# A change to a kernel

A Trainium2 kernel in raw Bass. Each change is traced through the code before it is run; then its result is given, and at the end why.

## The inputs

From the reference program:

~~~python
D_MODEL = 1024
BATCH = 1
SEQ = 256
DEPTH = 2
N_HEADS = 8
N_KV_HEADS = 2
HEAD_DIM = 64
GQA_GROUP = N_HEADS // N_KV_HEADS
WINDOW = 128
ATTN_BLOCK = WINDOW
Q_DIM = N_HEADS * HEAD_DIM
KV_DIM = N_KV_HEADS * HEAD_DIM
N_BUCKETS = 32
MAX_DISTANCE = 128
POOL_WINDOWS = (2, 4, 8, 16)
POOL_GROUPS = 4
POOL_GROUP_DIM = 128
POOL_DIM = POOL_GROUPS * POOL_GROUP_DIM
GMLP_CHUNK = 128
GMLP_GROUPS = 4
GMLP_DIM = 512
GMLP_GROUP_DIM = GMLP_DIM // GMLP_GROUPS
N_BRANCHES = 3
GATE_DIM = N_BRANCHES * D_MODEL
SPLIT_POINTS = (Q_DIM, Q_DIM + KV_DIM, Q_DIM + 2 * KV_DIM, Q_DIM + 2 * KV_DIM + POOL_DIM, Q_DIM + 2 * KV_DIM + POOL_DIM + GMLP_DIM, Q_DIM + 2 * KV_DIM + POOL_DIM + 2 * GMLP_DIM)
IN_DIM = Q_DIM + 2 * KV_DIM + POOL_DIM + 2 * GMLP_DIM + GATE_DIM
PEER_HEADS = 8
N_KEYS = 128
N_EXPERTS = N_KEYS * N_KEYS
PEER_TOPK = 16
PEER_QDIM = 256
PEER_HALF = PEER_QDIM // 2
PEER_BLOCK = 128
EPS = 1e-6
NEG_INF = -1e30
kernel_name = "hybrid_gated_swa_pool_gmlp_peer"
def setup_inputs(seed: int = 0) -> dict:
    key = jax.random.key(seed)
    ks = jax.random.split(key, 24)
    f32 = jnp.float32
    L, D = DEPTH, D_MODEL
    def nrm(k, shape, scale):
        return jax.random.normal(k, shape, f32) * scale
    return {
        "x": nrm(ks[0], (BATCH, SEQ, D), 1.0),
        "rel_bias": nrm(ks[1], (N_BUCKETS, N_HEADS), 0.5),
        "final_gain": 1.0 + nrm(ks[2], (D,), 0.02),
        "attn_norm_gain": 1.0 + nrm(ks[3], (L, D), 0.02),
        "w_in": nrm(ks[4], (L, D, IN_DIM), D ** -0.5),
        "b_gate": nrm(ks[5], (L, GATE_DIM), 0.02),
        "attn_sinks": nrm(ks[6], (L, N_HEADS), 0.5),
        "w_pool": nrm(ks[7], (L, POOL_GROUPS, POOL_GROUP_DIM, POOL_GROUP_DIM), POOL_GROUP_DIM ** -0.5),
        "pool_scale": 1.0 + nrm(ks[8], (L, POOL_DIM), 0.02),
        "gmlp_v_gain": 1.0 + nrm(ks[9], (L, GMLP_DIM), 0.02),
        "w_spatial": nrm(ks[10], (L, GMLP_GROUPS, GMLP_CHUNK, GMLP_CHUNK), GMLP_CHUNK ** -0.5),
        "b_spatial": 1.0 + nrm(ks[11], (L, GMLP_GROUPS, GMLP_CHUNK), 0.02),
        "w_branch_a": nrm(ks[12], (L, Q_DIM, D), Q_DIM ** -0.5),
        "w_branch_b": nrm(ks[13], (L, POOL_DIM, D), POOL_DIM ** -0.5),
        "w_branch_c": nrm(ks[14], (L, GMLP_DIM, D), GMLP_DIM ** -0.5),
        "w_out": nrm(ks[15], (L, D, D), D ** -0.5),
        "ffn_norm_gain": 1.0 + nrm(ks[16], (L, D), 0.02),
        "peer_w_query": nrm(ks[17], (L, D, PEER_HEADS * PEER_QDIM), D ** -0.5),
        "peer_sub_keys1": nrm(ks[18], (L, N_KEYS, PEER_HALF), PEER_HALF ** -0.5),
        "peer_sub_keys2": nrm(ks[19], (L, N_KEYS, PEER_HALF), PEER_HALF ** -0.5),
        "peer_expert_u": nrm(ks[20], (L, N_EXPERTS, D), D ** -0.5),
        "peer_expert_v": nrm(ks[21], (L, N_EXPERTS, D), PEER_HEADS ** -0.5),
    }
def setup_inputs(seed=0):
    import zlib
    import numpy as np
    out = dict(_drawn_inputs(seed))
    spreads = {}
    factors = {'final_gain': 2.777,
     'b_gate': 2.976,
     'attn_sinks': 4.851,
     'gmlp_v_gain': 3.179,
     'b_spatial': 2.674}
    for name, (base, spread) in spreads.items():
        noise = np.random.default_rng([zlib.crc32(name.encode()), seed]).standard_normal(out[name].shape)
        drawn = base * np.exp(spread * noise) if base else spread * noise
        out[name] = __import__('jax').numpy.asarray(drawn.astype(out[name].dtype))
    for name, factor in factors.items():
        out[name] = (out[name] * factor).astype(out[name].dtype)
    return out
~~~

## The kernel

This version passes the check below. Parts that the changes do not touch are left out, as marked.

~~~python
from contextlib import ExitStack
import numpy as np
import concourse.bass as bass
from concourse import mybir
F32 = mybir.dt.float32
F32R = mybir.dt.float32r
U32 = mybir.dt.uint32
ALU = mybir.AluOpType
ACT = mybir.ActivationFunctionType
AX = mybir.AxisListType
P = 128
D = 1024
KD = D // P
S = 256
TT = S // P
DEPTH = 2
HEADS, HD = 8, 64
QC = HEADS * HD // P
WINDOW = 128
BUCKETS, MAX_DIST = 32, 128
# ... lines 21 to 24 left out
PH, TOPK, NK = 8, 16, 128
HALF_N = 512
EPS = 1e-6
NEG = -1e30
# ... lines 29 to 36 stand in the diff
T_V = T_K + 1
T_PZ = T_V + 1
T_GU = T_PZ + GROUPS
T_GV = T_GU + GROUPS
T_MIX = T_GV + 4
MIX_HALF = BR * 6
T_WO = T_MIX + 2 * MIX_HALF
# ... lines 44 to 50 stand in the diff
T_HU = T_PU + PARKED
T_TU = T_HU + HELD
T_PV = T_TU + TAIL
T_MU = T_PV + EARLY
# ... lines 55 to 68 stand in the diff
C_WSP = C_WPOOL + GROUPS * P
C_AGAIN = C_WSP + GROUPS * P
C_FGAIN = C_AGAIN + KD
C_BGATE = C_FGAIN + KD
C_PSCALE = C_BGATE + BR * KD
# ... lines 74 to 78 left out
K_ID = 0
K_IOTA = K_ID + P
# ... lines 81 to 84 left out
K_END = K_OH + NDIST
PLAN = (
    [("h1T", "V")] * 4 + [("q", "A")] * 2 + [("kv", "A")] + [("lg0", "V")] * 2 + [("lg1", "V")] * 4
# ... lines 88 to 94 stand in the diff
NBANK = 8
NGV = sum(who == "V" for _, who in PLAN)
NGA = NG - NGV
# ... lines 98 to 110 left out
def program(nc, x_in, stream, consts_in, rel_in, fgain_in, out):
    ctx = ExitStack()
    with ctx:
        def sb(name, shape, dt=F32):
            return ctx.enter_context(nc.sbuf_tensor(name, shape, dt))
        def sem(name):
            return ctx.enter_context(nc.semaphore(name))
        area_base = -(-nc.sbuf_base // 32) * 32
        area = sb("area", [P, S * NK])
# ... lines 120 to 126 stand in the diff
        coef = sb("coef", [P, 2, 2, S], F32R)
# ... lines 128 to 133 stand in the diff
            a = used[0] if at is None else at
            if at is None:
                used[0] += n
# ... lines 137 to 147 left out
        gates_t = area[:, :].rearrange("p (e t) -> p e t", t=S)
# ... lines 149 to 182 left out
        row = part(TT, PH, 2, NK)
# ... lines 184 to 188 left out
        ca = part(TT, PH, TOPK, dt=U32)
        cb = part(TT, PH, TOPK, dt=U32)
        eq = part(PH, TOPK, TOPK)
# ... lines 192 to 211 stand in the diff
        ident = ids[:, K_ID:K_ID + P]
        iota = ids[:, K_IOTA:K_IOTA + P]
        cinv = maps[:, 0:GROUPS * S].rearrange("p (g t) -> p g t", g=GROUPS)
        tril = maps[:, GROUPS * S:]
        loaded = [sem(f"loaded{i}") for i in range(RING)]
        tiles_used = sem("tiles_used")
        x_loaded = sem("x_loaded")
# ... lines 219 to 229 left out
        lo_pool = sem("lo_pool")
        lo_vector = sem("lo_vector")
# ... lines 232 to 239 left out
        groups_done = sem("groups_done")
        taken_v = sem("taken_v")
        taken_a = sem("taken_a")
# ... lines 243 to 248 left out
        vhat_ready = sem("vhat_ready")
        gm_ready = sem("gm_ready")
        merged_ready = sem("merged_ready")
# ... lines 252 to 257 stand in the diff
        act_done = sem("act_done")
        held_stored = [sem(f"held_stored{i}") for i in range(2)]
        held_loaded = [sem(f"held_loaded{i}") for i in range(2)]
        product_ready = sem("product_ready")
        coef_hi = sem("coef_hi")
        coef_ready = sem("coef_ready")
        x_ready = sem("x_ready")
        fgain_loaded = sem("fgain_loaded")
# ... lines 266 to 272 stand in the diff
            sp.dma_start(x[:, :, :], x_in.rearrange("b (t p) d -> p (b t) d", p=P)).then_inc(x_loaded, 16)
            sp.dma_start(ids[:, :], consts_in[:, 0:2 * P]).then_inc(consts_loaded, 16)
            sp.dma_start(oh, consts_in[0:BUCKETS + 1, K_OH:K_END]).then_inc(rel_loaded, 16)
            sp.dma_start(relx[0:BUCKETS, :], rel_in).then_inc(rel_loaded, 16)
            def load(n, s, l):
                sp.dma_start(ring[:, s, :], stream[bass.ds(l * NT + n, 1)].rearrange("a p c -> (a p) c"))\
# ... lines 279 to 285 stand in the diff
                    load(s, s, l)
                sp.wait_ge(params_ready, l + 1)
                sp.dma_start(maps, consts_in[:, K_CINV:K_OH]).then_inc(maps_loaded, 16)
                for s in range(RING):
                    sp.wait_ge(lo_pool, l * LOP + (s + 2))
                    load(RING + s, s, l)
                sp.wait_ge(rel_written, 16)
                sp.dma_start(bias, bass.AP(scratch.tensor, P - 1, [[NDIST - 1, P], [P * NDIST, HEADS], [1, 2 * P]]))\
                    .then_inc(bias_loaded, 16)
                with sp.Fori(2, T_PU // RING + 1) as r:
                    for s in range(RING):
                        sp.wait_ge(lo_pool, l * LOP + r * RING + (s - RING + 2))
                        load(r * RING + s, s, l)
                def store(b, k):
                    sp.wait_ge(act_done, l * NK + b + 1)
                    sp.dma_start(held[bass.ds(b, 1)].rearrange("a p t -> (a p) t"), act[:, k, :])\
                        .then_inc(held_stored[k], 16)
                def load_behind(r, s):
                    sp.wait_ge(lo_pool, l * LOP + r * RING + (T_PU + s + 2))
# ... lines 305 to 309 left out
                with sp.Fori(1, PARKED // RING) as r:
                    for s in range(RING):
                        load_behind(r, s)
# ... lines 313 to 325 stand in the diff
                        reload(r * RING + s, s % 2)
                with sp.Fori(0, EARLY // RING - 1) as r:
                    for s in range(RING):
                        load_v(r, s, True)
                for s in range(RING):
# ... lines 331 to 346 stand in the diff
            for t in range(TT):
                sp.wait_ge(out_ready, t + 1)
                sp.dma_start(out.rearrange("b (t p) d -> p (b t) d", p=P)[:, t, :], x[:, t, :]).then_inc(out_written, 16)
            sp.wait_ge(out_written, 16 * TT)
        @block.gpsimd
        def _(pool):
            pool.memset(relx[BUCKETS:BUCKETS + 1, :], NEG).then_inc(rel_low, 1)
            pool.sem_inc(lo_pool, 1)
            pool.wait_ge(rel_low, 1)
            pool.wait_ge(rel_loaded, 32)
            pool.tensor_copy(relw.rearrange("p (h r) -> p h r", h=HEADS),
                             relx.unsqueeze(2).to_broadcast([BUCKETS + 1, HEADS, P // HEADS])).then_inc(rel_wide, 1)
            pool.wait_ge(rel_vector, 1)
            pool.wait_ge(loaded[RING - 1], 16)
            pool.dma_start(scratch.rearrange("h (r i) d -> (h r) i d", i=HEADS),
                           relv.unsqueeze(1).to_broadcast([P, HEADS, NDIST])).then_inc(rel_written, 16)
            pool.wait_ge(consts_loaded, 16)
            def subtract(s):
                pool.tensor_tensor(halves[:, s, 1, :], ring[:, s, :], halves[:, s, 0, :].bitcast(F32), ALU.subtract)\
                    .then_inc(lo_pool, 1)
# ... lines 367 to 373 stand in the diff
                low(3, 3, l)
                pool.wait_ge(maps_loaded, l * 16 + 16)
# ... lines 376 to 382 stand in the diff
                with pool.Fori(0, (MAIN - 1) // 2) as r:
                    low(r * 4 + (T_MU + 1), 1, l)
                    low(r * 4 + (T_MU + 3), 3, l)
                low(NT - 3, 1, l)
        @block.scalar
        def _(a):
            eps = stat[:, 15:16]
            one = stat[:, 12:13]
            def roots(base, wait):
                def squares(i):
                    wait(i)
                    hf, t = divmod(i, TT)
# ... lines 395 to 401 left out
                a.activation(stat[:, 0:2], stat[:, 0:2], ACT.Identity, bias=eps, scale=1.0 / D).then_inc(scal, 1)
                squares(3)
                a.wait_ge(scal, base + 5)
                for t in range(TT):
# ... lines 406 to 414 stand in the diff
                    a.wait_ge(loaded[s], l * (16 * NT // RING) + (n - s) * (16 // RING) + 16)
                    a.activation(halves[:, s, 0, :], ring[:, s, :], ACT.Copy).then_inc(hi_done, 1)
                def high_up_to(last):
                    while next_tile[0] <= last:
                        n = next_tile[0]
                        if n >= RING:
                            a.wait_ge(tiles_used, l * NT + (n - RING + 1))
                        high(n, n % RING)
                        next_tile[0] += 1
                def group(name):
                    while PLAN[g[0]][1] != "A":
                        g[0] += 1
                    assert PLAN[g[0]][0] == name, (PLAN[g[0]], name)
                    a.wait_ge(groups_done, l * NG + (g[0] + 1))
                    g[0] += 1
                    return bank[bank_of(g[0] - 1)]
# ... lines 431 to 436 left out
                roots(l * NSCAL, lambda i: a.wait_ge(x_ready, l * 4 + (i + 1)))
                for n in range(2):
                    a.wait_ge(loaded[n], l * (16 * NT // RING) + 16)
                    a.activation(par[:, n * TILE:(n + 1) * TILE], ring[:, n, :], ACT.Copy).then_inc(scal, 1)
                a.wait_ge(scal, l * NSCAL + 7)
                a.sem_inc(params_ready, 1)
# ... lines 443 to 477 left out
                for n in range(2):
                    b = group("pT0")
                    a.activation(pT0[:, 4 * n:4 * n + 4, :], b[:, :].rearrange("p (c t) -> p c t", c=4), ACT.Copy)\
                        .then_inc(taken_a, 1)
                for n in range(4):
                    b = group("pT1")
                    a.activation(pT1[:, 4 * n:4 * n + 4, :], b[:, :].rearrange("p (c t) -> p c t", c=4), ACT.Copy)\
                        .then_inc(taken_a, 1)
                for c in range(QC):
                    b = group("attn")
                    a.activation(attnT[0:HD, c, :], b[0:HD, 0:S], ACT.Copy)
                    a.activation(attnT[HD:P, c, :], b[HD:P, S:], ACT.Copy).then_inc(taken_a, 1)
                for hf in range(2):
                    for br in range(BR):
                        if 3 * hf + br >= 2:
                            a.wait_ge(taken_v, l * NGV + taken_before(first("gate") + 4 * (3 * hf + br - 1))[0])
                        for n in range(2):
                            high_up_to(T_MIX + 6 * (3 * hf + br) + 2 * n + 1 + 3)
                            b = group("gate")
                            for c in range(2):
                                col = C_BGATE + br * KD + hf * 4 + 2 * n + c
                                i = a.activation(sig[:, (3 * hf + br) % 2, 2 * n + c, :], b[:, c * S:(c + 1) * S],
                                                 ACT.Sigmoid, bias=par[:, col:col + 1])
# ... lines 501 to 506 stand in the diff
                    b = group("qq")
                    a.activation(qqT[:, h], b[:, :].rearrange("p (c t) -> p c t", c=2), ACT.Copy).then_inc(taken_a, 1)
                for n in range(8):
                    b = group("score")
                    a.activation(row[:, n // 4, 2 * (n % 4):2 * (n % 4) + 2].rearrange("p h c k -> p (h c k)"),
                                 b[:, :], ACT.Copy).then_inc(taken_a, 1)
                def gelu(k):
                    a.activation(act[:, k, :], bank_u[k][:, 0:S], ACT.Gelu_apprx_tanh).then_inc(act_done, 1)
                def park(r, s):
                    a.wait_ge(tiles_used, l * NT + r * RING + (T_PU + s + 1))
                    a.wait_ge(held_stored[s % 2], l * (8 * (EARLY - 2)) + r * (8 * RING) + 16 * (s // 2 + 1))
# ... lines 518 to 520 left out
                def turn(r, s):
                    a.wait_ge(tiles_used, l * NT + r * RING + (T_PU + s + 1))
# ... lines 523 to 528 left out
                a.activation(sel[:, 2], sel[:, 2], ACT.Exp).then_inc(gexp_ready, 1)
                a.activation(stat[:, 13:14], one, ACT.Gelu_apprx_tanh)
                with a.Fori(EXP_AT, PARKED // RING - 1) as r:
                    for s in range(RING):
# ... lines 533 to 562 stand in the diff
                        high(r * RING + (T_PV + RING + s), s)
                def main(p, s, block=None, last=False):
                    a.wait_ge(tiles_used, l * NT + p + (T_MU + 1))
                    if not last:
                        high(p + (T_MU + RING), s)
                    if block is not None:
                        k = 1 if s == 1 else 0
                        a.wait_ge(coef_ready, l * NK + block - 1)
# ... lines 571 to 582 left out
            roots(NSCAL * DEPTH, lambda i: a.wait_ge(x_ready, 4 * DEPTH + (i + 1)))
        @block.vector
        def _(v):
            v.memset(stat[:, 12:13], 1.0)
            v.memset(stat[:, 15:16], EPS).then_inc(chain, 1)
            v.sem_inc(lo_vector, 1)
            v.wait_ge(x_loaded, 16)
# ... lines 590 to 596 stand in the diff
                    ins.then_inc(chain, 1)
                    v.wait_ge(chain, l * NCHAIN + links[0])
                g = [0]
                def group(name):
                    while PLAN[g[0]][1] != "V":
                        g[0] += 1
                    assert PLAN[g[0]][0] == name, (PLAN[g[0]], name)
                    v.wait_ge(groups_done, l * NG + (g[0] + 1))
                    g[0] += 1
                    return bank[bank_of(g[0] - 1)]
# ... lines 607 to 609 left out
                def transposed(name, col):
                    for n in range(2):
# ... lines 612 to 617 left out
                        for t in range(TT):
                            v.wait_ge(hi_rows, l * 8 + (0 if name == "h1T" else 4) + 2 * n + t + 1)
                            hi, lo = (hT[:, c, 4 * n:4 * n + 4, t * P:(t + 1) * P] for c in range(2))
# ... lines 621 to 698 left out
                for hf in range(2):
                    for br in range(BR):
                        for n in range(2):
# ... lines 702 to 705 left out
                            v.wait_ge(taken_a, l * NGA + taken_before(g[0])[1])
                            if br == 0:
                                v.tensor_tensor(m, s, y, ALU.mult).then_inc(taken_v, 1)
# ... lines 709 to 717 left out
                for hf in range(2):
                    for t in range(TT):
                        b = group("wo")
                        xs = x[:, t, hf * HALF_N:(hf + 1) * HALF_N]
                        v.tensor_tensor(xs, xs, b[:, :], ALU.add).then_inc(taken_v, 1)
                rstd(3, 2, 4)
                diagonals()
                transposed("h2T", C_FGAIN)
                def then_search(ins):
                    links[0] += 1
# ... lines 728 to 734 stand in the diff
                    for t, h, c in rows:
                        i = v.max(val[:, t, h, c, 8 * k:8 * k + 8], row[:, t, h, c, :])
                    then_search(i)
                    for t, h, c in rows:
                        i = v.max_index(idx[:, t, h, c, 8 * k:8 * k + 8], val[:, t, h, c, 8 * k:8 * k + 8], row[:, t, h, c, :])
# ... lines 740 to 773 left out
                for c, rank in ((0, caf), (1, cbf)):
                    for t in range(TT):
# ... lines 776 to 780 left out
                        link(v.tensor_reduce(sel[:, c, t].rearrange("p (h j) -> p h j", h=PH), eq, AX.X, ALU.add))
                v.wait_ge(gexp_ready, l + 1)
                gs = small[:, 0:16].rearrange("p (t h) -> p t h", t=TT)
                link(v.tensor_reduce(gs, gate, AX.X, ALU.add))
                link(v.reciprocal(gs, gs))
# ... lines 786 to 812 stand in the diff
                        v.wait_ge(held_loaded[k], l * (8 * (EARLY - 2)) + (b - k) * 8)
                    else:
                        v.wait_ge(act_done, l * NK + (b if block is None else block) + 1)
                    full = act[:, k, :]
                    v.tensor_tensor(full, full, gates_t[:, bass.ds(b if block is None else block, 1), :].rearrange("p e t -> p (e t)"),
                                    ALU.mult).then_inc(product_ready, 1)
                    v.wait_ge(product_ready, l * NK + b + 1)
                    v.wait_ge(tiles_used, l * NT + used_at)
                    v.tensor_copy(coef[:, k, 0, :], full).then_inc(coef_hi, 1)
# ... lines 822 to 828 stand in the diff
                    for s in range(RING):
                        b = r * RING + s
                        gated(b, s % 2, b + T_PV, s, b + (T_PV - 1), block=r * RING + (s - 2))
                gated(EARLY, 0, T_MU + 2, 2, T_MU - 1)
                gated(EARLY + 1, 1, T_MU + 4, 0, T_MU)
                with v.Fori(1, MAIN // 2 - 1) as r:
                    for k in range(2):
# ... lines 836 to 845 stand in the diff
            v.reciprocal(stat[:, 4:6], stat[:, 2:4]).then_inc(rstd_ready, 1)
            v.wait_ge(fgain_loaded, 16)
            v.wait_ge(rstd_ready, 3 * DEPTH + 1)
            for t in range(TT):
                v.scalar_tensor_tensor(x[:, t, :], x[:, t, :], stat[:, 4 + t:5 + t], ring[:, 0, :], ALU.mult, ALU.mult)\
# ... lines 851 to 863 stand in the diff
                    prev = last_in_bank(g[0])
                    if prev is not None:
                        tv, ta = taken_before(prev + 1)
                        if PLAN[prev][1] == "V":
                            pe.wait_ge(taken_v, l * NGV + tv)
                        else:
                            pe.wait_ge(taken_a, l * NGA + ta)
                    g[0] += 1
                    return bank[bank_of(g[0] - 1)]
                def tile(n, k):
                    pe.wait_ge(lo_pool, l * LOP + n + 2)
# ... lines 875 to 880 left out
                def columns(n, o, second=None):
                    w = tile(n, KD)
                    for k in range(KD):
# ... lines 884 to 886 left out
                        if k == 0:
                            one.then_inc(tiles_used, 1)
# ... lines 889 to 910 left out
                for t in range(TT):
                    for k in range(KD):
                        rows = [hT[:, c, k, t * P:(t + 1) * P] for c in range(2)]
# ... lines 914 to 918 left out
                for blk, per in ((0, 4), (1, 2)):
                    width = (blk + 1) * P
                    for n in range(HEADS // per):
                        b = group(f"lg{blk}")
                        for u in range(per):
                            h = per * n + u
                            rows = slice(0, HD) if h < 4 else slice(HD, P)
# ... lines 926 to 935 left out
                for c in range(2):
                    for kh in range(2):
                        w = tile(T_GV + 2 * c + kh, 4)
                        for t in range(TT):
                            for k in range(4):
                                rows = [hT[:, e, 4 * kh + k, t * P:(t + 1) * P] for e in range(2)]
# ... lines 942 to 988 left out
                for hf in range(2):
                    for br, mixed in enumerate(mixed_h):
                        t0 = T_MIX + hf * MIX_HALF + br * 6
                        for n in range(2):
# ... lines 993 to 995 left out
                            i.then_inc(groups_done, 1)
                        if hf == 0:
                            pe.wait_ge(mixed_ready, l * BR + br + 1)
                        for n in range(2):
                            b = group("branch")
                            w = tile(t0 + 4 + n, 4)
                            for c in range(2):
                                for k in range(4):
# ... lines 1004 to 1006 left out
                                    if c == 0 and k == 0:
                                        one.then_inc(tiles_used, 1)
                            i.then_inc(groups_done, 1)
                b = [[group("wo") for _ in range(TT)] for _ in range(2)]
                for n, (hf, kq) in enumerate(WO_ORDER):
                    w = tile(T_WO + n, 2)
                    pe.wait_ge(merged_ready, l * 4 + kq + 1)
                    for t in range(TT):
                        for k in range(2):
                            rows = [merged_h[:, e, 2 * kq + k, t * P:(t + 1) * P] for e in range(2)]
                            one, i = product(b[hf][t][:, :], rows, (w[:, 0, k], w[:, 1, k]), kq == 0 and k == 0,
                                             kq == 3 and k == 1)
                            if t == 0 and k == 0:
                                one.then_inc(tiles_used, 1)
# ... lines 1021 to 1030 stand in the diff
                for h in range(PH):
                    b = group("qq")
                    for c in range(2):
                        i = columns(T_WQ + 2 * h + c, b[:, c * S:(c + 1) * S], l * 4 + 4 if h + c == 0 else None)
                    i.then_inc(groups_done, 1)
                pe.wait_ge(taken_a, l * NGA + taken_before(first("score"))[1])
                for n in range(8):
# ... lines 1038 to 1043 left out
                    i.then_inc(groups_done, 1)
                def u_product(s, k, opens=False, chunks=range(KD)):
                    w = halves[:, s].rearrange("p h (k c) -> p h k c", k=KD)
                    for c in chunks:
                        one, i = product(bank_u[k][:, 0:S], (w[:, 0, c], w[:, 1, c]), (hT[:, 0, c], hT[:, 1, c]), c == 0,
                                         c == KD - 1)
                        if opens and c == 0:
# ... lines 1051 to 1067 stand in the diff
                        pe.wait_ge(act_done, l * NK + (s - 1))
                    u_product(s, s % 2, opens=s == 0)
                def parked(r, s):
                    pe.wait_ge(lo_pool, l * LOP + r * RING + (T_PU + s + 2))
                    pe.wait_ge(act_done, l * NK + r * RING + (s - 1))
                    u_product(s, s % 2)
                with pe.Fori(1, PARKED // RING - 1) as r:
                    for s in range(RING):
                        parked(r, s)
                for s in range(RING):
# ... lines 1078 to 1114 stand in the diff
                with pe.Fori(0, MAIN // 2 - 1) as r:
                    u_main(r * 2 + (EARLY + 1), 1, 1)
                    v_product(r * 2 + EARLY, 2, 0)
                    u_main(r * 2 + (EARLY + 2), 3, 0)
                    v_product(r * 2 + (EARLY + 1), 0, 1)
# ... lines 1120 to 1140 left out
def lay_out(inp):
# ... lines 1142 to 1147 left out
    for l in range(DEPTH):
# ... lines 1149 to 1169 left out
        for hf in range(2):
# ... lines 1171 to 1175 left out
        wo = inp["w_out"][l].reshape(4, 2, P, 2, HALF_N).transpose(3, 0, 2, 1, 4).reshape(2, 4, P, TILE)
# ... lines 1177 to 1208 left out
~~~

## The check

Each version is built for the chip and then run in the instruction-level simulator with its race detector on. The run must end, and the outputs must be finite and agree with the reference within bounds. A version can fail by a data race, a semaphore race, a deadlock, NaN or inf, wrong values, a read of memory that it has not written, or a refusal by the build. The simulator fills memory that was never written with NaN and refuses most reads of bytes that still belong to an earlier tile.

## Change 1, to the kernel above

~~~diff
--- before.py
+++ after.py
@@ -29,8 +29,8 @@
 LOW = -3e38
 TILE = 1024
 RING = 4
-STEPS = 4
-BODY = 32
+FOUR = 4
+SETS = S // FOUR
 T_PARAM = 0
 T_Q = T_PARAM + 2
 T_K = T_Q + QC
@@ -44,7 +44,7 @@
 T_WQ = T_WO + 8
 T_PU = T_WQ + 2 * PH
 PARKED = 44
-HELD = 48
+HELD = 64
 TAIL = 4
 BESIDE = HELD + TAIL
 EARLY = PARKED + BESIDE
@@ -55,14 +55,12 @@
 NT = T_PU + 2 * NK
 assert T_PU % RING == 0 and PARKED % RING == 0 and HELD % RING == 0 and NK % RING == 0 and TAIL == RING == 4
 MAIN = NK - EARLY
-CHUNKS = 3
 EXP_AT = 8
 SEL_AT = 2
-PER = BODY * CHUNKS // KD
-assert PER * (S // 2 // BODY) == HELD and PER % RING == 0
+assert SETS == HELD
 HIS = NT - 2
-LOP = T_HU + MAIN
-LOV = BESIDE + NK
+LOP = T_PV + MAIN
+LOV = NK
 TERMS = ((0, 0), (0, 1), (1, 0))
 C_SK = 0
 C_WPOOL = C_SK + 2 * NK
@@ -88,7 +86,7 @@
     + [("pz", "V")] * 2 + [("gu", "A")] * 2 + [("gv", "A")] * 2 + [("pT0", "A")] * 2 + [("pT1", "A")] * 4
     + [("attn", "A")] * 4 + [("gmlp", "V")] * 2 + [("pool", "V")] * 2
     + ([("gate", "A")] * 2 + [("branch", "V")] * 2) * (2 * BR)
-    + [("wo", "V")] * 4 + [("h2T", "V")] * 4 + [("qq", "A")] * 8 + [("score", "A")] * 8 + [("sel", "A")] * 2
+    + [("wo", "V")] * 4 + [("h2T", "V")] * 4 + [("qq", "A")] * 8 + [("score", "A")] * 8
 )
 WO_ORDER = [(hf, 2 * half + kq) for half in range(2) for hf in range(2) for kq in range(2)]
 NG = len(PLAN)
@@ -120,7 +118,9 @@
         assert nc.sbuf_base == area_base + 4 * S * NK
         ring = sb("ring", [P, RING, TILE])
         halves = sb("halves", [P, RING, 2, TILE], F32R)
+        x_base = -(-nc.sbuf_base // 32) * 32
         x = sb("x", [P, TT, D])
+        assert nc.sbuf_base == x_base + 4 * TT * D
         hT = sb("hT", [P, 2, KD, S], F32R)
         act = sb("act", [P, 2, S])
         coef_base = -(-nc.sbuf_base // 32) * 32
@@ -128,6 +128,7 @@
         assert nc.sbuf_base == coef_base + 4 * 2 * 2 * S
         ids = sb("ids", [P, 2 * P])
         stat = sb("stat", [P, 16])
+        weight = sb("weight", [P, P])
         used = [0]
         def part(*shape, dt=F32, at=None):
             n = int(np.prod(shape))
@@ -192,20 +193,23 @@
         sel = part(3, TT, P)
         used[0] = max(used[0], used_mix)
         assert used[0] <= S * NK, used[0]
-        x_row = x[:, :, :].rearrange("p t d -> p (t d)")
-        selT = x_row[:, 0:3 * S].rearrange("p (c t) -> p c t", c=3)
-        onehot1 = x_row[:, 3 * S:7 * S].rearrange("p (s u k) -> p s u k", s=STEPS, u=2)
-        onehot2 = nc.alloc_sbuf_tensor_at("onehot2", [P, STEPS, 2, NK], F32, offset=coef_base)
+        x_home = nc.dram_tensor("x_home", (P, TT, D), F32).ap()
+        onehot1 = coef[:, :, :, :].rearrange("p k a t -> p (k a t)").rearrange("p (b u k) -> p b u k", b=2, u=FOUR)
+        onehot2 = nc.alloc_sbuf_tensor_at("onehot2", [P, 2, FOUR, 2, NK], F32R, offset=x_base)
+        weight_hi = onehot2[:, 1, 0].rearrange("p h k -> p (h k)")
+        relw_home = nc.alloc_sbuf_tensor_at("rel_rows", [P, NK], F32, offset=coef_base)
         bank = [ctx.enter_context(nc.psum_tensor(f"bank{i}", [P, HALF_N], F32)) for i in range(NBANK)]
         acc = bank[0:4]
-        bank_g = bank[4:6]
         bank_u = bank[6:8]
+        bank_g = bank[2:6]
+        key1T, key2T = (bank[0][:, c * S:(c + 1) * S] for c in range(2))
+        weightT, weight_low = (bank[1][:, c * S:(c + 1) * S] for c in range(2))
         idf = bank[4][:, :].rearrange("p (t h c r) -> p t h c r", t=TT, h=PH, c=2)
         caf, cbf = (bank[5][:, c * S:(c + 1) * S].rearrange("p (t h r) -> p t h r", t=TT, h=PH) for c in range(2))
         act_row = act[:, :, :].rearrange("p s t -> p (s t)")
         relv = act_row[:, 0:NDIST]
         relx = act_row[0:BUCKETS + 1, NDIST:NDIST + HEADS]
-        relw = onehot2[0:BUCKETS + 1, 0, 0, :]
+        relw = relw_home[0:BUCKETS + 1, :]
         oh = area[0:BUCKETS + 1, S * NK - NDIST:S * NK]
         scratch = nc.dram_tensor("rel_scratch", (HEADS, P, NDIST), F32).ap()
         held = nc.dram_tensor("held_blocks", (EARLY, P, S), F32).ap()
@@ -252,6 +256,14 @@
         shifted_ready = sem("shifted_ready")
         gexp_ready = sem("gexp_ready")
         sel_ready = sem("sel_ready")
+        x_saved = sem("x_saved")
+        sel_turned = sem("sel_turned")
+        weights_hi = sem("weights_hi")
+        weights_low = sem("weights_low")
+        weight_half = sem("weight_half")
+        mask_ready = sem("mask_ready")
+        low_placed = sem("low_placed")
+        side_copied = sem("side_copied")
         onehots_ready = sem("onehots_ready")
         outer_done = sem("outer_done")
         table_ready = sem("table_ready")
@@ -266,7 +278,6 @@
         out_ready = sem("out_ready")
         out_written = sem("out_written")
         NQ = S // 2
-        NG4 = S // 4
         block = ctx.enter_context(nc.Block())
         @block.sync
         def _(sp):
@@ -279,7 +290,7 @@
                     .then_inc(loaded[s], 16)
             for k in range(2):
                 sp.sem_inc(held_stored[k], 16)
-            with sp.Fori(0, DEPTH) as l:
+            for l in range(DEPTH):
                 sp.wait_ge(lo_pool, l * LOP + 1)
                 sp.wait_ge(lo_vector, l * LOV + 1)
                 for s in range(RING):
@@ -313,13 +324,13 @@
                         store(r * RING + (s - 2), s % 2)
                 with sp.Fori(0, BESIDE // RING) as r:
                     for s in range(RING):
-                        sp.wait_ge(lo_vector, l * LOV + r * RING + (s + 2))
+                        sp.wait_ge(lo_pool, l * LOP + r * RING + (T_HU + s + 2))
                         load(r * RING + (T_HU + RING + s), s, l)
                         store(r * RING + (PARKED + s - 2), s % 2)
                 def reload(b, k):
                     sp.dma_start(act[:, k, :], held[bass.ds(b, 1)].rearrange("a p t -> (a p) t")).then_inc(held_loaded[k], 16)
                 def load_v(r, s, more):
-                    sp.wait_ge(lo_vector, l * LOV + r * RING + (BESIDE + s + 2))
+                    sp.wait_ge(lo_vector, l * LOV + r * RING + (s + 2))
                     load(r * RING + (T_PV + RING + s), s, l)
                     if more:
                         sp.wait_ge(coef_ready, l * NK + r * RING + (s + 1))
@@ -331,16 +342,18 @@
                     load_v(EARLY // RING - 1, s, s < 2)
                 for s in range(RING):
                     if s in (0, 1, 3):
-                        sp.wait_ge(lo_pool, l * LOP + (T_HU + 1 + (1, 2, 0, 3)[s]))
+                        sp.wait_ge(lo_pool, l * LOP + (T_PV + 1 + (1, 2, 0, 3)[s]))
                     else:
-                        sp.wait_ge(lo_vector, l * LOV + (BESIDE + EARLY + 2))
+                        sp.wait_ge(lo_vector, l * LOV + (EARLY + 2))
                     load(T_MU + RING + s, s, l)
+                sp.wait_ge(outer_done, (l + 1) * NQ)
+                sp.dma_start(x[:, :, :], x_home).then_inc(x_loaded, 16)
                 with sp.Fori(2, 2 * MAIN // RING) as r:
                     for s in range(RING):
                         if s % 2:
-                            sp.wait_ge(lo_pool, l * LOP + r * 2 + (T_HU + 1 + (s - 1) // 2))
+                            sp.wait_ge(lo_pool, l * LOP + r * 2 + (T_PV + 1 + (s - 1) // 2))
                         else:
-                            sp.wait_ge(lo_vector, l * LOV + r * 2 + (BESIDE + EARLY - 1 + s // 2))
+                            sp.wait_ge(lo_vector, l * LOV + r * 2 + (EARLY - 1 + s // 2))
                         load(r * RING + (T_MU + s), s, l)
             sp.wait_ge(x_ready, 4 * DEPTH + 4)
             sp.dma_start(ring[:, 0, :], fgain_in).then_inc(fgain_loaded, 16)
@@ -367,7 +380,7 @@
             def low(n, s, l):
                 pool.wait_ge(hi_done, l * HIS + n - 1)
                 subtract(s)
-            with pool.Fori(0, DEPTH) as l:
+            for l in range(DEPTH):
                 pool.wait_ge(params_ready, l + 1)
                 pool.sem_inc(lo_pool, 2)
                 low(2, 2, l)
@@ -376,7 +389,7 @@
                 for g in range(GROUPS):
                     i = pool.tensor_tensor(wsp[:, g, :], par[:, C_WSP + g * P:C_WSP + (g + 1) * P], tril, ALU.mult)
                 i.then_inc(wsp_ready, 1)
-                with pool.Fori(1, T_HU // RING) as r:
+                with pool.Fori(1, T_PV // RING) as r:
                     for s in range(RING):
                         low(r * RING + s, s, l)
                 low(T_MU, 0, l)
@@ -406,9 +419,8 @@
                     i = a.activation(stat[:, 2 + t:3 + t], stat[:, 6 + t:7 + t], ACT.Sqrt, bias=stat[:, t:t + 1],
                                      scale=1.0 / D)
                 i.then_inc(root_ready, 1)
-            a.sem_inc(table_ready, 2)
             a.wait_ge(chain, 1)
-            with a.Fori(0, DEPTH) as l:
+            for l in range(DEPTH):
                 g = [0]
                 next_tile = [2]
                 def high(n, s):
@@ -501,6 +513,7 @@
                             i.then_inc(taken_a, 1)
                 high_up_to(T_WO + 7 + 3)
                 roots(l * NSCAL + 9, lambda i: a.wait_ge(taken_v, l * NGV + taken_before(first("wo") + i + 1)[0]))
+                a.dma_start(x_home, x[:, :, :]).then_inc(x_saved, 16)
                 high_rows("h2T")
                 for h in range(PH):
                     high_up_to(T_WQ + 2 * h + 1 + 3)
@@ -533,30 +546,44 @@
                         turn(r, s)
                 for s in range(RING):
                     if s == SEL_AT:
-                        for t in range(TT):
-                            b = group("sel")
-                            a.activation(selT[:, :, t * P:(t + 1) * P], b[:, 0:3 * P].rearrange("p (c t) -> p c t", c=3),
-                                         ACT.Copy).then_inc(taken_a, 1)
+                        a.wait_ge(sel_turned, l + 1)
+                        a.wait_ge(x_saved, l * 16 + 16)
+                        a.activation(weight_hi, weightT, ACT.Copy).then_inc(weights_hi, 1)
+                        a.activation(weight[:, :], weightT[:, 0:P], ACT.Copy).then_inc(weight_half, 1)
                     turn(PARKED // RING - 1, s)
-                def hold(n, i):
-                    a.wait_ge(tiles_used, l * NT + n + (T_HU + i + 1))
-                    high(n + (T_HU + RING + i), i % RING)
-                    a.wait_ge(held_stored[i % 2], l * (8 * (EARLY - 2)) + n * 8 + (8 * PARKED + 16 * (i // 2 + 1)))
+                def hold(i):
+                    a.wait_ge(tiles_used, l * NT + (T_HU + i + 1))
+                    high(T_HU + RING + i, i % RING)
+                    a.wait_ge(held_stored[i % 2], l * (8 * (EARLY - 2)) + (8 * PARKED + 16 * (i // 2 + 1)))
                     gelu(i % 2)
-                with a.Fori(0, NQ // BODY) as j:
-                    def table(g4):
-                        a.wait_ge(outer_done, l * NQ + j * BODY + (STEPS + 2 * (g4 + 1)))
-                        a.activation(gates_t[:, :, bass.ds(j * (2 * BODY) + 4 * g4, 4)],
-                                     bank_g[g4 % 2][:, :].rearrange("p (t e) -> p e t", t=4), ACT.Copy)\
-                            .then_inc(table_ready, 1)
-                    for q in range(BODY):
-                        if q % 2:
-                            table(q // 2)
-                        for c in range(CHUNKS * q, CHUNKS * (q + 1)):
-                            if c % KD == KD - 1:
-                                hold(j * PER, c // KD)
+                def weighted(n):
+                    if n == SETS // 2:
+                        a.wait_ge(onehots_ready, l * SETS + n)
+                        a.activation(weight[:, :], weightT[:, P:S], ACT.Copy).then_inc(weight_half, 1)
+                    a.wait_ge(low_placed, l * SETS + n + 1)
+                    a.wait_ge(weight_half, 2 * l + 1 + n // (SETS // 2))
+                    for u in range(2, FOUR):
+                        rows = onehot2[:, n % 2, u, 0, :]
+                        t = (n * FOUR + u) % P
+                        i = a.activation(rows, rows.bitcast(F32), ACT.Copy, scale=weight[:, t:t + 1])
+                    i.then_inc(onehots_ready, 1)
+                def side(q):
+                    a.wait_ge(outer_done, l * NQ + q + 1)
+                    a.activation(gates_t[:, :, 2 * q:2 * q + 2],
+                                 bank_g[q % 4][:, :].rearrange("p (t h e) -> p h e t", t=2, h=2)[:, 0], ACT.Copy)\
+                        .then_inc(side_copied, 1)
+                weighted(0)
+                for n in range(SETS):
+                    if n >= 1:
+                        side(2 * n - 2)
+                        side(2 * n - 1)
+                    if n + 1 < SETS:
+                        weighted(n + 1)
+                    hold(n)
+                side(NQ - 2)
+                side(NQ - 1)
                 for i in range(TAIL):
-                    hold(HELD, i)
+                    hold(HELD + i)
                 with a.Fori(0, EARLY // RING) as r:
                     for s in range(RING):
                         a.wait_ge(tiles_used, l * NT + r * RING + (T_PV + s + 1))
@@ -590,7 +617,7 @@
             v.sem_inc(x_ready, 4)
             v.wait_ge(rel_product, 1)
             v.tensor_copy(relv, bank[0][:, 0:NDIST]).then_inc(rel_vector, 1)
-            with v.Fori(0, DEPTH) as l:
+            for l in range(DEPTH):
                 links = [1]
                 def link(ins):
                     links[0] += 1
@@ -728,7 +755,7 @@
                     ins.then_inc(chain, 1)
                     v.wait_ge(chain, l * NCHAIN + links[0])
                     v.memset(stat[:, 14:15], 0.0)
-                v.wait_ge(taken_a, l * NGA + NGA - 2)
+                v.wait_ge(taken_a, l * NGA + NGA)
                 v.memset(stat[:, 14:15], 0.0)
                 rows = [(t, h, c) for t in range(TT) for h in range(PH) for c in range(2)]
                 for k in range(2):
@@ -786,27 +813,44 @@
                 for t in range(TT):
                     i = v.tensor_tensor(gate[:, t], gate[:, t], gs[:, t].unsqueeze(2).to_broadcast([P, PH, TOPK]), ALU.mult)
                 i.then_inc(sel_ready, 1)
+                v.wait_ge(sel_turned, l + 1)
+                v.wait_ge(x_saved, l * 16 + 16)
+                v.wait_ge(weights_hi, l + 1)
+                v.tensor_tensor(weight_low, weightT, weight_hi.bitcast(F32), ALU.subtract).then_inc(weights_low, 1)
+                v.wait_ge(weights_low, l + 1)
+                def onehots(n):
+                    if n >= 2:
+                        v.wait_ge(outer_done, l * NQ + 2 * (n - 1))
+                    ts = slice(n * FOUR, (n + 1) * FOUR)
+                    keys1, keys2, low_weights = (c[:, ts].unsqueeze(2).to_broadcast([P, FOUR, NK])
+                                                 for c in (key1T, key2T, weight_low))
+                    numbers = iota.unsqueeze(1).to_broadcast([P, FOUR, NK])
+                    hi, lo = (onehot2[:, n % 2, :, c, :] for c in range(2))
+                    v.tensor_tensor(hi, keys2, numbers, ALU.is_equal).then_inc(mask_ready, 1)
+                    v.tensor_tensor(onehot1[:, n % 2], keys1, numbers, ALU.is_equal)
+                    v.wait_ge(mask_ready, l * SETS + n + 1)
+                    v.tensor_tensor(lo, hi.bitcast(F32), low_weights, ALU.mult)
+                    v.tensor_tensor(hi[:, 0:2], hi[:, 0:2].bitcast(F32),
+                                    weightT[:, n * FOUR:n * FOUR + 2].unsqueeze(2).to_broadcast([P, 2, NK]), ALU.mult)\
+                        .then_inc(low_placed, 1)
+                def add_side(q):
+                    v.wait_ge(side_copied, l * NQ + q + 1)
+                    g2 = gates_t[:, :, 2 * q:2 * q + 2]
+                    v.tensor_tensor(g2, g2, bank_g[q % 4][:, :].rearrange("p (t h e) -> p h e t", t=2, h=2)[:, 1], ALU.add)\
+                        .then_inc(table_ready, 1)
+                onehots(0)
+                for n in range(SETS):
+                    if n + 1 < SETS:
+                        onehots(n + 1)
+                    if n >= 1:
+                        add_side(2 * n - 2)
+                        add_side(2 * n - 1)
+                add_side(NQ - 2)
+                add_side(NQ - 1)
                 def low(n, s):
                     v.wait_ge(hi_done, l * HIS + n - 1)
                     v.tensor_tensor(halves[:, s, 1, :], ring[:, s, :], halves[:, s, 0, :].bitcast(F32), ALU.subtract)\
                         .then_inc(lo_vector, 1)
-                with v.Fori(0, NQ // BODY) as j:
-                    v.wait_ge(taken_a, l * NGA + NGA)
-                    def onehots(q):
-                        s = q % STEPS
-                        v.wait_ge(outer_done, l * NQ + j * BODY + (q + 1))
-                        for u in range(2):
-                            key1, key2, weight = (selT[:, c, bass.ds(j * (2 * BODY) + (2 * q + u), 1)] for c in range(3))
-                            v.tensor_scalar(onehot1[:, s, u, :], iota, key1, None, ALU.is_equal)
-                            i = v.tensor_scalar(onehot2[:, s, u, :], iota, key2, weight, ALU.is_equal, ALU.mult)
-                        i.then_inc(onehots_ready, 1)
-                    for q in range(BODY):
-                        for i in range(PER):
-                            if q == max(KD * i // CHUNKS - 1, 0):
-                                low(j * PER + (T_HU + i), i % RING)
-                        onehots(q)
-                for i in range(TAIL):
-                    low(T_TU + i, i)
                 def gated(b, k, n, s, used_at, block=None, last=False):
                     low(n, s)
                     if block is not None and not last:
@@ -822,7 +866,7 @@
                     v.wait_ge(coef_hi, l * NK + b + 1)
                     v.tensor_tensor(coef[:, k, 1, :], full, coef[:, k, 0, :].bitcast(F32), ALU.subtract)\
                         .then_inc(coef_ready, 1)
-                v.wait_ge(table_ready, l * NG4 + (NG4 + 2))
+                v.wait_ge(table_ready, (l + 1) * NQ)
                 for s in range(RING):
                     gated(s, s % 2, s + T_PV, s, s + (T_PV - 1), block=(s - 2) % EARLY, last=s < 2)
                 with v.Fori(1, EARLY // RING) as r:
@@ -836,10 +880,12 @@
                         gated(r * 2 + (EARLY + k), k, r * 4 + (T_MU + 2 + 2 * k), (2, 0)[k], r * 4 + (T_MU - 1 + 2 * k))
                 gated(NK - 2, 0, NT - 2, 2, NT - 5)
                 gated(NK - 1, 1, NT - 1, 3, NT - 3)
+                v.wait_ge(x_loaded, 16 * (l + 2))
                 v.wait_ge(tiles_used, l * NT + NT)
                 for hf in range(2):
                     for t in range(TT):
-                        v.tensor_copy(x[:, t, hf * HALF_N:(hf + 1) * HALF_N], acc[2 * t + hf][:, :]).then_inc(x_ready, 1)
+                        xs = x[:, t, hf * HALF_N:(hf + 1) * HALF_N]
+                        v.tensor_tensor(xs, xs, acc[2 * t + hf][:, :], ALU.add).then_inc(x_ready, 1)
                 v.wait_ge(x_ready, l * 4 + 8)
                 assert links[0] == NCHAIN + 1, links[0]
             v.wait_ge(root_ready, 3 * DEPTH + 1)
@@ -851,13 +897,12 @@
                     .then_inc(out_ready, 1)
         @block.tensor
         def _(pe):
-            pe.sem_inc(outer_done, STEPS)
             pe.wait_ge(consts_loaded, 16)
             pe.wait_ge(rel_loaded, 32)
             pe.wait_ge(rel_wide, 1)
             pe.matmul(bank[0][:, 0:NDIST], relw, oh, start=True, stop=True).then_inc(rel_product, 1)
             pe.wait_ge(rel_vector, 1)
-            with pe.Fori(0, DEPTH) as l:
+            for l in range(DEPTH):
                 g = [0]
                 def group(name):
                     assert PLAN[g[0]][0] == name, (PLAN[g[0]], name)
@@ -1021,10 +1066,6 @@
                         if kq == 3:
                             i.then_inc(groups_done, 1)
                 pe.wait_ge(taken_v, l * NGV + taken_before(first("h2T"))[0])
-                for t in range(TT):
-                    for hf in range(2):
-                        pe.matmul(acc[2 * t + hf][:, :], ident, x[:, t, hf * HALF_N:(hf + 1) * HALF_N], start=True,
-                                  stop=True)
                 pe.wait_ge(diag_ready, l * 2 + 2)
                 transpose_rows("h2T")
                 pe.wait_ge(scaled, l * 4 + 3)
@@ -1051,17 +1092,17 @@
                             one.then_inc(tiles_used, 1)
                     if chunks[-1] == KD - 1:
                         i.then_inc(tiles_used, 1)
-                def v_product(b, s, k):
-                    pe.wait_ge(lo_vector, l * LOV + b + (BESIDE + 2))
+                def v_product(b, s, k, opens=False):
+                    pe.wait_ge(lo_vector, l * LOV + b + 2)
                     pe.wait_ge(coef_ready, l * NK + b + 1)
                     for t in range(TT):
-                        for a, e in TERMS:
+                        for n, (a, e) in enumerate(TERMS):
                             for hf in range(2):
                                 i = pe.matmul(acc[2 * t + hf][:, :], coef[:, k, a, t * P:(t + 1) * P],
-                                              halves[:, s, e, hf * HALF_N:(hf + 1) * HALF_N], start=False, stop=True,
+                                              halves[:, s, e, hf * HALF_N:(hf + 1) * HALF_N], start=opens and n == 0, stop=True,
                                               skip_group_check=True)
                     i.then_inc(tiles_used, 1)
-                pe.wait_ge(taken_a, l * NGA + NGA - 2)
+                pe.wait_ge(taken_a, l * NGA + NGA)
                 for s in range(RING):
                     pe.wait_ge(lo_pool, l * LOP + (T_PU + s + 2))
                     if s >= 2:
@@ -1078,37 +1119,35 @@
                     if s == SEL_AT:
                         pe.wait_ge(sel_ready, l + 1)
                         for t in range(TT):
-                            b = group("sel")
-                            for c in range(3):
-                                i = pe.transpose(b[:, c * P:(c + 1) * P], sel[:, c, t, :], ident)
-                            i.then_inc(groups_done, 1)
+                            for c, o in enumerate((key1T, key2T, weightT)):
+                                i = pe.transpose(o[:, t * P:(t + 1) * P], sel[:, c, t, :], ident)
+                        i.then_inc(sel_turned, 1)
                         assert g[0] == NG
                     parked(PARKED // RING - 1, s)
-                def held(n, i, chunks):
-                    if 0 in chunks:
-                        pe.wait_ge(lo_vector, l * LOV + n + (i + 2))
-                        pe.wait_ge(act_done, l * NK + n + (PARKED + i - 1))
-                    u_product(i % RING, i % 2, chunks=chunks)
-                with pe.Fori(0, NQ // BODY) as j:
-                    for q in range(BODY):
-                        s, g4 = q % STEPS, q // 2
-                        pe.wait_ge(onehots_ready, l * NQ + j * BODY + (q + 1))
-                        if q % 2 == 0:
-                            pe.wait_ge(table_ready, l * NG4 + j * (BODY // 2) + (g4 + 1))
+                def held(i):
+                    pe.wait_ge(lo_pool, l * LOP + (T_HU + i + 2))
+                    pe.wait_ge(act_done, l * NK + (PARKED + i - 1))
+                    u_product(i % RING, i % 2)
+                for n in range(SETS):
+                    held(n)
+                    pe.wait_ge(onehots_ready, l * SETS + n + 1)
+                    for q in (2 * n, 2 * n + 1):
+                        if q >= 4:
+                            pe.wait_ge(table_ready, l * NQ + q - 3)
                         for u in range(2):
-                            o = (2 * q + u) % 4 * NK
-                            i = pe.matmul(bank_g[g4 % 2][:, o:o + NK], onehot1[:, s, u, :], onehot2[:, s, u, :],
-                                          start=True, stop=True)
+                            row = 2 * (q % 2) + u
+                            i = pe.matmul(bank_g[q % 4][:, u * S:(u + 1) * S], onehot1[:, n % 2, row, :],
+                                          onehot2[:, n % 2, row].rearrange("p h k -> p (h k)"), start=True, stop=True)
                         i.then_inc(outer_done, 1)
-                        for c in range(CHUNKS * q, CHUNKS * (q + 1)):
-                            held(j * PER, c // KD, [c % KD])
                 for i in range(TAIL):
-                    held(HELD, i, range(KD))
-                with pe.Fori(0, EARLY // RING) as r:
+                    held(HELD + i)
+                for s in range(RING):
+                    v_product(s, s, s % 2, opens=s == 0)
+                with pe.Fori(1, EARLY // RING) as r:
                     for s in range(RING):
                         v_product(r * RING + s, s, s % 2)
                 def u_main(b, s, k):
-                    pe.wait_ge(lo_pool, l * LOP + b + (T_HU - EARLY + 2))
+                    pe.wait_ge(lo_pool, l * LOP + b + (T_PV - EARLY + 2))
                     pe.wait_ge(act_done, l * NK + b - 1)
                     u_product(s, k)
                 u_main(EARLY, 0, 0)
~~~

### Trace

1. Hunks in order.
- Constants: FOUR=4, SETS=64, HELD=64, so BESIDE=68, EARLY=112, MAIN=16. LOP=T_PV+MAIN, LOV=NK.
- PLAN drops two "sel" groups.
- New: `weight` [P,P], `x_home` (DRAM), `onehot1` as a view of `coef`, `onehot2` (F32R) over `x`, `relw_home` over `coef`.
- PSUM: `bank_g`=banks 2–5, keys in bank 0, `weightT` and `weight_low` in bank 1.
- Eight new semaphores; layer loops become Python loops.
- Sync: low-half waits move to `lo_pool`; `x` is reloaded from `x_home`.
- Pool: covers tiles up to T_PV.
- Scalar: saves `x`; `weight_hi`, `weighted`, `side`, `hold`.
- Vector: `weight_low`, `onehots`, `add_side`; final add into `x`.
- Tensor: identity seeding removed, `opens` starts `acc`, transposes into banks 0 and 1, outer products.

2. Tile counts. T_MU=T_PU+44+64+4+112=T_PU+224, plus 2·MAIN=32 gives T_PU+256=NT. Pool increments T_PV times before T_MU, then once per main u tile: T_MU, the loop `(MAIN-1)//2`=7 trips of two, and NT-3, giving 16=MAIN. LOP agrees. Vector's `low` now runs only in `gated`: 128=LOV. `held(i)` waits `lo_pool` ≥ T_HU+i+2, the pattern of `parked`. These counts close.

3. Semaphore totals per layer. `outer_done` 128=NQ, with the initial STEPS removed; `table_ready` 128, with the initial 2 removed; `side_copied` 128; `low_placed`, `mask_ready`, `onehots_ready` 64; `weight_half` 2, waited at 2l+1 and 2l+2. `x_loaded` is 16 at start, then 32 and 48, waited at 16(l+2). All targets are reachable.

4. Can the loop deadlock? Vector order: onehots(0), onehots(1), onehots(2), add_side(0), add_side(1), onehots(3). onehots(2) needs `outer_done`≥2, from set 0 on Tensor, which needs held(0) and weighted(0). Set 2 (q=4) needs `table_ready`≥1, from add_side(0), which needs side(0), which needs `outer_done`≥1. Scalar order: weighted(0), weighted(1), hold(0), side(0), side(1), weighted(2), hold(1). held(1) needs `act_done`≥44, met by the last turn; held(2) needs 45, from hold(0). At n=63, q=127 needs `table_ready`≥124, add_side(123), issued in Vector's trip 62. No cycle appears.

5. `x` under `onehot2`. Size 2·4·2·128=2048 words equals TT·D. Scalar saves `x` after `roots`, which waited on `taken_v` for all four "wo" groups. Both first writers wait on `x_saved` ≥ 16l+16. The reload waits `outer_done` ≥ (l+1)·128, after the last matmul on `onehot2`. The final add waits `x_loaded` and `tiles_used`. Closed.

6. `weight_hi` is `onehot2[:, 1, 0]`. Scalar writes it, Vector reads it after `weights_hi`, and onehots(1) overwrites it after `v.wait_ge(weights_low, l + 1)`. Closed by that line.

7. `onehot1[:, n % 2]` is written with no increment, but the later instruction carries `low_placed`; weighted(n) waits for it and Tensor waits `onehots_ready`. Reuse at n≥2 waits `outer_done` ≥ 2(n−1), which covers set n−2. The first `coef` write in `gated` follows `table_ready` ≥ 128(l+1). Closed.

8. Inside `onehots`: `v.tensor_tensor(lo, hi.bitcast(F32), ...)` reads `hi`, and the next Vector instruction overwrites `hi[:, 0:2]` with no wait. This is a write after a read in one strict FIFO queue; the Trainium skill's "VectorE: DVE Perf Modes" warns only of same-engine read-after-write, and the read of the mask is guarded by `mask_ready`. It stays a possible report. Each instruction takes one PSUM input, and `weight_low` is a 4-byte PSUM write, so the operands are legal.

9. Bank 1, first accesses. Scalar issues
`a.activation(weight_hi, weightT, ACT.Copy).then_inc(weights_hi, 1)` and then
`a.activation(weight[:, :], weightT[:, 0:P], ACT.Copy).then_inc(weight_half, 1)`.
Vector waits `sel_turned`, `x_saved`, `weights_hi` ≥ l+1, then runs
`v.tensor_tensor(weight_low, weightT, weight_hi.bitcast(F32), ALU.subtract)`.
`weightT` is bank 1 columns 0:256 and `weight_low` is bank 1 columns 256:512, all 128 partitions. Is Scalar's second read of bank 1 ordered against Vector's read and write there? `weights_hi` fires when the first activation completes. That same moment releases Vector, while Scalar goes on to its second activation. Vector never waits on `weight_half`; only `weighted` on Scalar does. The second activation has no wait on `weights_low`. So in layer 0 Scalar reads bank 1 columns 0:128 while Vector reads 0:256 and writes 256:512. The Trainium skill's "PSUM — Partial Sum Buffer" states that two engines on one bank and quadrant collide, whether reads or writes and even at disjoint columns. Nothing orders this pair on any schedule. The bytes written are disjoint from those Scalar reads, so the conflict is at bank level.

10. Bank 1 at n=32. `weighted(32)` waits `onehots_ready` ≥ 32, its own weighted(31), which protects `weight`. It then reads `weightT[:, P:S]` before its `low_placed` wait. Known finished on Vector at that point: onehots(31), through `low_placed` ≥ 32, and nothing of onehots(32). onehots(32) is released by `outer_done` ≥ 62, the same value as side(61) just before, and it reads `weight_low` and `weightT`. This is a second unordered pair in bank 1, read against read.

11. Banks 2–5. side(q) waits `outer_done` ≥ q+1, add_side(q) waits `side_copied` ≥ q+1, and Tensor rewrites bank q%4 after `table_ready` ≥ q−3, which is add_side(q−4). The three engines take turns per bank. Banks 4 and 5 earlier held `idf`, `caf`, `cbf`, read before `sel_ready`, on which Tensor waits. These close.

12. `acc`, banks 0–3. The first `v_product` waits `coef_ready` ≥ 1, behind `table_ready` 128, so keys, weights and tables are consumed. Each `acc` is a whole bank and `start=opens and n == 0` starts each once. Bank 0 and 1 transposes follow `taken_a` ≥ NGA and `sel_ready`; four fp32 transposes per bank accumulate nothing.

13. Values. Rows 0, 1 get mask·weight from Vector and rows 2, 3 from Scalar with `weight[:, t]`, t=(4n+u)%128; at n=32, t=2 maps to token 130 of the second half. The matmul gives [hi|lo] per token; `side` copies h=0 and `add_side` adds h=1. The arithmetic agrees with the old table.

14. `gates_t` covers the area where `sel` lives; side(0) follows the transposes through `outer_done`. Removed waits (`taken_a` ≥ NGA for `selT`, the old `table_ready` gate) are replaced by `sel_turned` and step 11. The `weight` tile adds 512 bytes per partition; the area helper's lines are left out, so no total is formed. The `relw` consumers are unchanged in shape and dtype.

15. Weighing. Counts, deadlock, aliases of `x` and `coef`, and values close. The unordered pair of step 9 exists on every schedule and is met first, in layer 0; step 10 repeats it later; step 8 is only possible. Both bank 1 pairs touch no byte that the other engine writes, so a check working on bytes alone would miss them, which leaves room for a pass. The forecast is a PSUM bank conflict on bank 1 between Scalar and Vector.

Verdict before the run: it fails with a data race (chance of passing: 36 in 100).

### Result

The version failed with a data race.

~~~text
PsumBankConflict: PSUM bank conflict (core 0): DVE READ(bank1) and the earlier Activation READ(bank1) both use PSUM bank 1, partitions 0-31, and nothing orders them: the earlier instruction is Activation instruction #281 and engine DVE is only synchronized with Activation instructions through #280.
Prior Instruction I-1535 : ACT Activation out=[dt.float32@weight_set:[[128, 128], [1, 128]]] in=[dt.float32@bank1_set:[[512, 128], [1, 128]], 0, 1, 0] func=ActivationFunctionType.Copy  update:S[weight_half]++1
Current Instruction I-4582 : DVE TensorTensor wait:S[weights_hi]>=1 out=[dt.float32@bank1_set+256:[[512, 128], [1, 256]]] in=[dt.float32@bank1_set:[[512, 128], [1, 256]], dt.float32@onehot2_53_set+1024:[[2048, 128], [1, 256]]] op=AluOpType.subtract  update:S[weights_low]++1
~~~

## Trying a fix

Step 9 found this fault: the message's Activation #281 (I-1535, updating `weight_half`) reads bank 1 unordered with I-4582, the DVE subtract released by `weights_hi`. Step 10 names the repeat at set 32. Vector must wait for `weight_half` before the subtract, and again before `onehots(32)` reads bank 1.

~~~diff
--- before.py
+++ after.py
@@ -817,4 +817,5 @@
                 v.wait_ge(x_saved, l * 16 + 16)
                 v.wait_ge(weights_hi, l + 1)
+                v.wait_ge(weight_half, 2 * l + 1)
                 v.tensor_tensor(weight_low, weightT, weight_hi.bitcast(F32), ALU.subtract).then_inc(weights_low, 1)
                 v.wait_ge(weights_low, l + 1)
@@ -822,4 +823,6 @@
                     if n >= 2:
                         v.wait_ge(outer_done, l * NQ + 2 * (n - 1))
+                    if n == SETS // 2:
+                        v.wait_ge(weight_half, 2 * l + 2)
                     ts = slice(n * FOUR, (n + 1) * FOUR)
                     keys1, keys2, low_weights = (c[:, ts].unsqueeze(2).to_broadcast([P, FOUR, NK])
~~~

The first wait puts both Scalar reads before the subtract. At set 32 Scalar already holds `low_placed` for set 31, and Vector now stays out of bank 1 until the second half is copied. That copy needs `outer_done` 62, whose `table_ready` target is 58, met by `add_side(57)` before `onehots(32)`, so no cycle forms. No count or space changes. The remaining risk is a later fault that the first one hid, such as step 8's overwrite of `hi` or one in left-out lines. Chance of passing: 77 in 100.

The patched version failed with a data race.

~~~text
RaceCondition: Single-core race (core 0)
WRITE(onehot2_53) without proper synchronization with prior op READ(onehot2_53) which is DVE instruction #386, but this WRITE is only synchronized with DVE instructions through #384.
Prior Instruction I-4588 : DVE TensorTensor wait:S[mask_ready]>=1 out=[dt.float32r@onehot2_53_set+128:[[2048, 128], [256, 4], [1, 128]]] in=[dt.float32@onehot2_53_set:[[2048, 128], [256, 4], [1, 128]], dt.float32@bank1_set+256:[[512, 128], [1, 4], [0, 128]]] op=AluOpType.mult 
Current Instruction I-4589 : DVE TensorTensor out=[dt.float32r@onehot2_53_set:[[2048, 128], [256, 2], [1, 128]]] in=[dt.float32@onehot2_53_set:[[2048, 128], [256, 2], [1, 128]], dt.float32@bank1_set:[[512, 128], [1, 2], [0, 128]]] op=AluOpType.mult  update:S[low_placed]++1
~~~

### A second try, on top of the first

The bank 1 conflict is gone, since the run now gets past the subtract; the next fault, which it hid, is the one step 8 left as possible. The prior instruction I-4588, DVE #386, is the `lo` product: it reads all four rows of `hi`. The current one, I-4589, overwrites rows 0 and 1 through `hi[:, 0:2]` in place. DVE has waited on `mask_ready`, which covers #384, the comparison; #385 is the `onehot1` comparison, and nothing covers #386. Change 1 wrote both lines. A repair has to let the `lo` product finish before the overwrite. Neither product can go without the mask, so the order cannot simply be swapped. A second `mask_ready` increment serves, because only Vector waits on that semaphore; each set then adds two. Scalar's overwrites of rows 2 and 3 already follow `low_placed`, and its rewrite of `weight` follows `onehots_ready`.

~~~diff
--- before.py
+++ after.py
@@ -832,6 +832,7 @@
                     v.tensor_tensor(hi, keys2, numbers, ALU.is_equal).then_inc(mask_ready, 1)
                     v.tensor_tensor(onehot1[:, n % 2], keys1, numbers, ALU.is_equal)
-                    v.wait_ge(mask_ready, l * SETS + n + 1)
-                    v.tensor_tensor(lo, hi.bitcast(F32), low_weights, ALU.mult)
+                    v.wait_ge(mask_ready, 2 * (l * SETS + n) + 1)
+                    v.tensor_tensor(lo, hi.bitcast(F32), low_weights, ALU.mult).then_inc(mask_ready, 1)
+                    v.wait_ge(mask_ready, 2 * (l * SETS + n) + 2)
                     v.tensor_tensor(hi[:, 0:2], hi[:, 0:2].bitcast(F32),
                                     weightT[:, n * FOUR:n * FOUR + 2].unsqueeze(2).to_broadcast([P, 2, NK]), ALU.mult)\
~~~

Set n brings `mask_ready` to 2(64l+n)+1 after the comparison and one more after the `lo` product, and both values are waited for before the next increment is issued, so no count can be met early. Only Vector uses the semaphore, so no other wait shifts and no cycle forms. No space is added. Other same-engine overwrites go round through `outer_done` or their own semaphores. What remains is a hidden fault further on, or one in left-out lines. Chance of passing: 80 in 100.

The patched version passed the check.

The run confirms that the added increment and wait remove the report on `hi`, with both bank 1 waits in place; the wait at set 32 was not tested alone, and the patched version was not run on a chip. The patch cures the reported fault.

## Why change 1 failed

The rule for the first fault: two engines may not use one PSUM bank and 32-partition quadrant unordered, reads and disjoint columns included. The Trainium skill's "PSUM — Partial Sum Buffer" states it. Before the change Scalar copied the "sel" banks into `selT` in SBUF, and Vector took keys and weights from there after `taken_a`, so Vector did not read the "sel" groups from PSUM.

The rule for the second: the check wants a later instruction that overwrites bytes ordered after an earlier read of them, on one engine too, and queue order alone did not satisfy it. Before the change each `onehot2` row was formed by one `tensor_scalar` from `iota`, with no overwrite in place.

By that page a chip would be harmed by the first fault where the accesses overlap: a collision error and wrong reads. A write that meets only a read landed intact there, and Scalar only reads bank 1 here (not run). No harm on a chip is shown for the second.

The trace in hindsight. The forecast was right, and step 9 decided it. One count is false: step 12 gives four transposes per bank, but only bank 0 takes four; bank 1 takes two, both into `weightT`, since Vector writes `weight_low`. Nothing in the forecast rests on that count.

The doubt of step 15, that a check on bytes alone would miss the pair, is settled: the first message reports read against read per bank. Step 8's possible report came in the second run, so queue order was not enough for the check. Step 10's pair at n=32 was reported in no run: the first two ended before set 32, and the first try ordered it together with step 9's. Step 14 formed no space total because lines were left out; the build accepted the kernel.

To carry over. When a change puts two tensors in one PSUM bank, or lets Scalar and Vector both read one, list every access to that bank and check that each two accesses by different engines in one 32-partition quadrant are ordered: the later one must follow a wait, direct or through other waits, that covers the completion of the earlier one. Reads against reads and disjoint columns count. When an instruction overwrites what an earlier one on the same engine reads, look for a wait or an explicit drain between them that covers the earlier one as well.
